# A change to a kernel

A Trainium2 kernel in raw Bass. Each change is traced through the code before it is run; then its result is given, and at the end why.

## The inputs

From the reference program:

~~~python
D_MODEL = 1024
BATCH = 1
SEQ = 1024
DEPTH = 1
HEAD_DIM = 64
FOX_HEADS = 8
DIL_GROUPS = ((128, 1), (512, 4), (2048, 16))
DIL_HEADS_PER_GROUP = 4
DIL_HEADS = DIL_HEADS_PER_GROUP * len(DIL_GROUPS)
D_FF = 4 * D_MODEL
ROPE_THETA = 500000.0
ROPE_DIM = HEAD_DIM // 4
Q_BLOCK = 128
EPS = 1e-6
NEG_INF = -1e30
FOX_W = FOX_HEADS * HEAD_DIM
DIL_W = DIL_HEADS * HEAD_DIM
DIL_OUT_W = DIL_HEADS_PER_GROUP * HEAD_DIM
IN_SPLIT_SIZES = (FOX_W, FOX_W, FOX_W, FOX_HEADS, DIL_W, DIL_W, DIL_W, D_MODEL, D_MODEL)
D_IN = sum(IN_SPLIT_SIZES)
kernel_name = 'hybrid_fox_dilated_gated_block'
_drawn_inputs = setup_inputs
def setup_inputs(seed: int = 0) -> dict:
    key = jax.random.key(seed)
    ks = jax.random.split(key, 12)
    f32 = jnp.float32
    def nrm(k, shape, fan_in):
        return jax.random.normal(k, shape, f32) * (fan_in ** -0.5)
    return {
        'x': jax.random.normal(ks[0], (BATCH, SEQ, D_MODEL), f32),
        'norm_attn_g': 1.0 + 0.02 * jax.random.normal(ks[1], (DEPTH, D_MODEL), f32),
        'w_in': nrm(ks[2], (DEPTH, D_MODEL, D_IN), D_MODEL),
        'b_forget': 2.0 + 0.5 * jax.random.normal(ks[3], (DEPTH, FOX_HEADS), f32),
        'w_branch_a': nrm(ks[4], (DEPTH, FOX_W, D_MODEL), FOX_W),
        'w_branch_b': nrm(ks[5], (DEPTH, DIL_OUT_W, D_MODEL), DIL_OUT_W),
        'w_out': nrm(ks[6], (DEPTH, D_MODEL, D_MODEL), D_MODEL),
        'norm_mlp_g': 1.0 + 0.02 * jax.random.normal(ks[7], (DEPTH, D_MODEL), f32),
        'w_up': nrm(ks[8], (DEPTH, D_MODEL, D_FF), D_MODEL),
        'w_down': nrm(ks[9], (DEPTH, D_FF, D_MODEL), D_FF),
        'norm_final_g': 1.0 + 0.02 * jax.random.normal(ks[10], (D_MODEL,), f32),
    }
def setup_inputs(seed=0):
    import zlib
    import numpy as np
    out = dict(_drawn_inputs(seed))
    spreads = {}
    factors = {'norm_attn_g': 6.822, 'norm_mlp_g': 8.932, 'norm_final_g': 8.483}
    for name, (base, spread) in spreads.items():
        noise = np.random.default_rng([zlib.crc32(name.encode()), seed]).standard_normal(out[name].shape)
        drawn = base * np.exp(spread * noise) if base else spread * noise
        out[name] = __import__('jax').numpy.asarray(drawn.astype(out[name].dtype))
    for name, factor in factors.items():
        out[name] = (out[name] * factor).astype(out[name].dtype)
    return out
~~~

## The kernel

This version passes the check below. Parts that the changes do not touch are left out, as marked.

~~~python
from contextlib import ExitStack
import concourse.bass as bass
from concourse import mybir
ALU = mybir.AluOpType
ACT = mybir.ActivationFunctionType
BF16 = mybir.dt.bfloat16
F32 = mybir.dt.float32
F32R = mybir.dt.float32r
AX_X = mybir.AxisListType.X
P = 128
D = 1024
S = 1024
KC = D // P
HD = 64
# ... lines 15 to 105 left out
    both = [j for j in keys[0] if j in keys[1]]
# ... lines 107 to 126 left out
    d = dil_of(t)
    if d in (None, 1):
        return ap[:, 2 * a * P:2 * (a + 1) * P]
    v = ap.rearrange("p (l r) -> p r l", r=d)
    return v[:, a, :] if d == 4 else v[:, 4 * a:4 * a + 4, :]
def pair_view(ap, t):
    return ap.rearrange("p (r l) -> p r l", r=4) if dil_of(t) == 16 else ap
def group_half(ap, t, half):
    d = dil_of(t) or 1
    if d == 1:
        return ap[:, half * HALF:(half + 1) * HALF]
    n = HALF // d
    return ap.rearrange("p (r l) -> p r l", r=d)[:, :, half * n:(half + 1) * n]
def after(eng, sem, n):
    if n > 0:
        eng.wait_ge(sem, n)
def build(nc, x, g_attn, w_in, b_forget, w_branch, w_out, g_mlp, w_up, w_down, g_final, rope, f_rows, r_rows, x_mid, hidden, out):
    w_in_v = w_in.rearrange("(k p) n -> p k n", p=P)
    w_br_v = w_branch.rearrange("(k p) n -> p k n", p=P)
    w_out_v = w_out.rearrange("(k p) n -> p k n", p=P)
    w_up_v = w_up.rearrange("(k p) n -> p k n", p=P)
    w_dn_v = w_down.rearrange("(c j e p) n -> p c e j n", j=2, e=2, p=P)
    x_t = x.rearrange("(t p) d -> p t d", p=P)
    out_t = out.rearrange("(t p) d -> p t d", p=P)
    with ExitStack() as ctx:
        def sb(name, shape, dt):
            return ctx.enter_context(nc.sbuf_tensor(name, shape, dt))
        def sem(name):
            return ctx.enter_context(nc.semaphore(name))
        base = nc.bump_sbuf(212 * 1024)[0]
        def at(name, shape, dt, kb):
            return nc.alloc_sbuf_tensor_at(name, shape, dt, offset=base + kb * 1024)
        hspl = at("hspl", [P, 2, KC, S], F32R, 0)
        work = at("work", [P, 12 * 1024], F32R, 64)
        keep = at("keep", [P, 8 * 1024], F32, 112)
        raw = [at(f"raw{i}", [P, 1024], F32, (148, 144)[i]) for i in range(2)]
        wsp = [at(f"wsp{i}", [P, 2, 1024], F32R, (160, 152)[i]) for i in range(2)]
        tmp = at("tmp", [P, 7, 1024], F32, 168)
        fbias = [at(f"fbias{i}", [P, 2, S], F32, 196 + 8 * i) for i in range(2)]
        q_fox = at("q_fox", [P, 2, 2, 2 * P], F32R, 192)
        probs_third = at("probs_third", [P, 2 * P], F32, 92)
        pt_odd = at("pt_odd", [P, 2048], F32R, 128)
        up_b = [at(f"up_b{j}", [P, 2, 4, HALF], F32R, 64 + 16 * j) for j in range(3)]
        up_t2 = at("up_t2", [P, 2, 4, HALF], F32, 96)
        up_t13 = [at(f"up_t13_{k}", [P, 2, 2, HALF], F32R, 8 * k) for k in range(4)]
        up_t4b = at("up_t4b", [P, 2, 2, 4, HALF], F32R, 32)
        HI_KB = ((184, 192, 200), (154, 158, 162))
        LO_KB = ((188, 196, 206), (144, 180, 148))
        a_hi_t = [[at(f"a_hi{s}_{b}", [P, 2 + b // 2, HALF], F32R, HI_KB[s][b]) for b in range(3)] for s in range(2)]
        a_lo_t = [[at(f"a_lo{s}_{b}", [P, 2 + b // 2, HALF], F32R, LO_KB[s][b]) for b in range(3)] for s in range(2)]
        a_raw_t = [[at(f"a_raw{s}_{b}", [P, 2 + b // 2, HALF], F32, LO_KB[s][b]) for b in range(3)] for s in range(2)]
        spare = [at(f"spare{i}", [P, 3, HALF], F32, 168 + 6 * i) for i in range(2)]
        FORM_KB = (64, 80, 96, 0, 16, 32, 48)
        dn_b = [at(f"dn_b{j}", [P, 2, 2, 2, HALF], F32R, FORM_KB[j]) for j in range(7)]
        dn_raw = [at(f"dn_raw{j}", [P, 2, 2, 2, HALF], F32, FORM_KB[j]) for j in range(7)]
        f_sq = at("f_sq", [P, 4, HALF], F32, FORM_KB[P1])
        f_acc = at("f_acc", [P, 1024], F32, FORM_KB[P6])
        f_g = at("f_g", [P, 1024], F32, FORM_KB[P6] + 4)
        y_tile = [at(f"y{i}", [P, 1024], F32, FORM_KB[(P2, P5, P7, P4)[i // 2]] + 4 * (i % 2))[:] for i in range(8)]
        ident = sb("ident", [P, P], F32)
        ident_b = sb("ident_b", [P, P], BF16)
        diag_b = sb("diag_b", [P, P], BF16)
        dil_bias = sb("dil_bias", [P, 3, P], F32)
        mean_w = sb("mean_w", [P, P], F32)
        spread_f = sb("spread_f", [P, 2, P], F32)
        spread = sb("spread", [P, 2, P], F32R)
        o_part = sb("o_part", [P, 2 * P], F32)
        inv_rows = sb("inv_rows", [P, P], F32)
        dil_stat = sb("dil_stat", [P, len(DILATIONS) * 8, 2, 4], F32)
        fox_stat = sb("fox_stat", [P, 2, STEPS * N_FOX], F32)
        rowinv = sb("rowinv", [P, STEPS * N_FOX], F32)
        xstat = sb("xstat", [P, KC], F32)
        xrstd = sb("xrstd", [P, KC], F32)
        ga_g = sb("ga_g", [P, KC], F32)
        gm_g = sb("gm_g", [P, KC], F32)
        warm_c = sb("warm_c", [P, 1], F32)
        eps_c = sb("eps_c", [P, 1], F32)
        bfor = sb("bfor", [P, 1], F32)
        PS = [ctx.enter_context(nc.psum_tensor(f"ps{i}", [P, 1024], F32)) for i in range(4)]
        k_st = [[work[:, (2 * b + h) * 1024:(2 * b + h + 1) * 1024] for h in range(2)] for b in range(2)]
        v_nat = work[:, 4 * 1024:6 * 1024].rearrange("p (t a d) -> p t a d", t=8, a=4)
        v_part = (v_nat[:, :, 0:4:3, :], v_nat[:, :, 1:3, :])
        q_dil = work[:, 6144:7168].rearrange("p (b s c) -> p b s c", b=2, s=2)
        def q_st(B):
            return (q_dil if B < BLOCKS * N_DIL else q_fox)[:, B % 2]
        def pt(B, part):
            if B < BLOCKS * N_DIL:
                a = 8192 + 2048 * (B % 2) + 1024 * part
                ap = work[:, a:a + 1024]
            elif B % 2:
                ap = work[:, 6144:8192] if part else pt_odd[:, :]
            else:
                ap = work[:, 8192 + 2048 * part:8192 + 2048 * (part + 1)]
            return ap.rearrange("p (j e c) -> p j e c", e=2, c=P)
        def pt_tiles(G, part, a, b):
            j = tiles_of(G)[0][0] - block_keys(G // 2)[0]
            return pt(G // 2, part)[:, j + a:j + b, G % 2, :]
        alpha_nat = work[:, 11264:11456].rearrange("p (g i s h) -> p g i s h", g=3, i=8, s=2)
        alpha_st = work[0:8, 8192:8192 + 3072].rearrange("p (g c) -> p g c", g=3)
        k_raw, v_raw = tmp[:, 4, :], tmp[:, 5, :]
        rope_c, rope_s = tmp[:, 0, :], tmp[:, 1, :]
        psc = [PS[0], PS[1]]
        def psp(u, g):
            return (PS[0] if u <= N_DIL and g % 2 else PS[3])[:, HALF:2 * HALF]
        pso = PS[3][:, 0:HALF]
        def o_bank(B):
            if B < BLOCKS * N_DIL:
                return PS[1][:, HALF:HALF + 2 * P] if B % 2 else pso[:, 0:2 * P]
            return pso[:, 0:2 * P]
        inv_bank = pso[0:STEPS, 2 * P:3 * P]
        def score_bias(G, n):
            t, s = divmod(G, STEPS)
            if t >= N_DIL:
                return fbias[t % 2][:, head_of(s), 0:n * P]
            if dil_of(t) == 16:
                return dil_bias[:, 2, :]
            return dil_bias[:, 2 - n:2, :].rearrange("p a c -> p (a c)")
        stat_nat = tmp[:, 1, 0:192].rearrange("p (w x c) -> p w x c", w=2, c=4)
        neg_nat, sum_nat = (tmp[:, 1, 96 * w:96 * w + 96].rearrange("p (g c) -> p g c", g=3) for w in range(2))
        mix_e = tmp[:, 1, 192:288].rearrange("p (g c) -> p g c", g=3)
        mix_r = tmp[:, 1, 288:384].rearrange("p (g c) -> p g c", g=3)
        top = tmp[:, 1, 384:416]
        lrow = [tmp[0:8, 0, :], tmp[0:8, 1, :], tmp[0:8, 3, :]]
        inv_wide = tmp[:, 5, :]
        def stat(G, w):
            t, s = divmod(G, STEPS)
            if t >= N_DIL:
                c = (t - N_DIL) * STEPS + head_of(s) * 8 + query_tile(s)
                return fox_stat[:, w, c:c + 1]
            c = t % 2 * 2 + head_of(s)
            return dil_stat[:, t // 2 * 8 + query_tile(s), w, c:c + 1]
        def q_raw(t):
            return tmp[:, 2 + t % 2, :]
        def probs(G):
            if G < STEPS * N_DIL:
                return probs_third[:, :] if G % 3 == 2 else tmp[:, 6, HALF + (G % 3) * 256:HALF + (G % 3 + 1) * 256]
            return tmp[:, G % 2, :]
        br_in = work[:, :].rearrange("p (s k c) -> p s k c", s=2, k=6)
        og = keep[:, 0:6144].rearrange("p (g c) -> p g c", g=3)
        ob = keep[:, 6144:8192]
        kp = keep[:, :].rearrange("p (k c) -> p k c", k=KC)
        gate0 = (tmp[:, 4, :], tmp[:, 2, :])
        def x_tile(i):
            return keep[:, i * 1024:(i + 1) * 1024]
        forget = [x_tile(i)[0:FOX_HEADS] for i in range(4, 8)]
        left, right = slice(0, HALF), slice(HALF, 2 * HALF)
        def ps_bank(i):
            return PS[i // 2][:, (i % 2) * HALF:(i % 2 + 1) * HALF]
        def bank_a(q):
            return ps_bank(q % 2)
        def bank_c(q):
            return ps_bank(2 + q % 4)
        def bank_b(q):
            return ps_bank(6 + q % 2 if q < UP else 6)
        def bank_e(q):
            return bank_c(q) if q < UP else ps_bank(7)
        def h_tile(k, e):
            return kp[:, k + 4 * e, :] if (k, e) != (3, 1) else tmp[:, 2, :]
        def form_place(j):
            return ((0, 0), (0, 1), (1, 0), (1, 1), (2, 0), (2, 1), (2, 2))[j]
        def a_part(n, j, part, k):
            b, i = form_place(j)
            cols = k * P if n < UP else k * 256 + n % 2 * P
            return (a_hi_t, a_lo_t)[part][form_of(n) % 2][b][:, i, cols:cols + P]
        def third_raw(q):
            return a_raw_t[q % 2][2] if q < 2 else spare[q % 2]
# ... lines 293 to 329 left out
        consts = sem("consts")
# ... lines 331 to 601 left out
                load_a(q, "a22")
                if n == UP - 1:
                    load_form(0, P6)
                if n >= 2:
                    store_t(n - 2)
                if n >= 1:
                    store_u21(n - 1)
                if n == UP - 1:
                    load_form(1, P1)
                    load_form(0, P2)
                sp.wait_ge(done, PRODUCT[n, P2])
                load_a(q, "a12")
                store_u11(n)
                if n == 3:
                    reload(0)
            load_form(1, P6)
            load_form(0, P5)
            load_form(0, P7)
            store_u22(UP - 1)
            sp.wait_ge(c12_ok, UP - 1)
            reload(2)
            load_form(0, P4)
            store_t(UP - 2)
            store_u21(UP - 1)
            sp.wait_ge(u11_out[0], 16 * (UP // 2))
            sp.wait_ge(u22_out[0], 16 * (UP // 2))
            reload(1)
            load_form(0, P3)
            sp.wait_ge(r12_ok, UP)
            reload(3)
            def load_unit(u):
                sp.wait_ge(a_lo, A_FORM[u - 2, 2])
                load_a(u, "a21")
                load_a(u, "a22")
                sp.wait_ge(done, last_use(u - 2, P1))
                load_a(u, "a11")
                sp.wait_ge(done, last_use(u - 2, P2))
                load_a(u, "a12")
            load_unit(UP + 2)
            sp.wait_ge(t_ok, 4 * UP - 1)
            sp.wait_ge(u11_out[1], 16 * (UP // 2))
            reload(4)
            store_t(UP - 1)
            sp.wait_ge(t3_out, 16 * UP)
            sp.wait_ge(u22_out[1], 16 * (UP // 2))
            reload(6)
            sp.wait_ge(t1_out, 16 * UP)
            sp.wait_ge(t2_out, 16 * UP)
            reload(5)
            sp.wait_ge(u21_out, 16 * UP)
            sp.wait_ge(t4_out, 16 * UP)
            reload(7)
            for j in (P2, P5, P7, P4, P3):
                load_form(1, j)
            for n in range(UP + 3, NB):
                c, pos = divmod(n - UP, 4)
                if pos % 2 and form_of(n) + 2 < N_FORM:
                    load_unit(form_of(n) + 2)
                if pos == 0 and c < 7:
                    for j in D_ORDER:
                        load_form(c + 1, j)
                if n == NB - 4:
                    sp.wait_ge(done, PRODUCT[NB - 5, P6])
                    sp.dma_start(f_g[:], g_final).then_inc(gfin_in, 16)
            for n, i in enumerate(Y_ORDER):
                sp.wait_ge(y_ok, n + 1)
                sp.dma_start(out_t[:, i, :], y_tile[i]).then_inc(y_out, 16)
            sp.wait_ge(y_out, 16 * 8)
        @block.gpsimd
        def _(pool):
            n = [0]
            def step(ins):
                n[0] += 1
                ins.then_inc(consts, 1)
            def settle():
                pool.wait_ge(consts, n[0])
            step(pool.memset(ident[:], 0.0))
            step(pool.memset(ident_b[:], 0.0))
            step(pool.memset(diag_b[:], 0.0))
            step(pool.memset(dil_bias[:], 0.0))
# ... lines 682 to 687 stand in the diff
                                        pattern=[[-1, P]], channel_multiplier=1))
            step(pool.affine_select(out=diag_b[:], in_=diag_b[:], compare_op=ALU.is_ge, fill=BIG,
                                    base=0, pattern=[[-1, P]], channel_multiplier=1))
            step(pool.affine_select(out=dil_bias[:, 0, :], in_=dil_bias[:, 0, :], compare_op=ALU.is_ge, fill=BIG,
                                    base=0, pattern=[[1, P]], channel_multiplier=-1))
            for m in (1, 2):
                step(pool.affine_select(out=dil_bias[:, m, :], in_=dil_bias[:, m, :], compare_op=ALU.is_ge, fill=BIG,
                                        base=0, pattern=[[-1, P]], channel_multiplier=1))
            settle()
            step(pool.affine_select(out=dil_bias[:, 2, 0:64], in_=dil_bias[:, 2, 0:64], compare_op=ALU.is_ge, fill=BIG,
                                    base=63, pattern=[[0, 64]], channel_multiplier=-1))
            sv = spread_f[:].rearrange("p a (h d) -> p a h d", h=2)
            for r in range(2):
# ... lines 701 to 707 stand in the diff
                for k in range(KC):
                    pe.wait_ge(ready, n0 + k + 1)
                    for half in range(2):
                        cols = slice(half * HALF, (half + 1) * HALF)
                        for n, (wp, mp) in enumerate(((0, 0), (0, 1), (1, 0))):
                            ins = pe.matmul(ps[:, cols], w(wp, k), mv(mp, k)[:, cols], start=(k == 0 and n == 0),
                                            stop=(k == KC - 1 and n == 2), skip_group_check=True)
                return ins
            def split_products(ps, w, mv, ks):
                ins = None
                for half in range(2):
                    cols = slice(half * HALF, (half + 1) * HALF)
                    for k in range(ks):
                        for n, (wp, mp) in enumerate(((0, 0), (0, 1), (1, 0))):
                            ins = pe.matmul(ps[:, cols], w(wp, k), mv(mp, k)[:, cols],
                                            start=(k == 0 and n == 0), stop=(k == ks - 1 and n == 2))
                return ins
            def w_of(c):
                return lambda part, k: wsp[c % 2][:, part, k * P:(k + 1) * P]
            def h_at(part, k):
                return hspl[:, part, k, :]
            pe.wait_ge(consts, N_CONST)
            for half in range(2):
                for c in range(KC):
                    n = half * KC + c
                    if c == 0:
                        pe.wait_ge(x_scaled, 4 * half + 4)
                    if n >= 4:
                        pe.wait_ge(xlo, n - 3)
                    bank = PS[(n % 4) // 2][:, (n % 2) * HALF:(n % 2 + 1) * HALF]
                    for t in range(4):
                        ins = pe.transpose(bank[:, t * P:(t + 1) * P], x_tile(4 * half + t)[:, c * P:(c + 1) * P], ident[:])
                    ins.then_inc(xt_done, 1)
                cols = slice(half * HALF, (half + 1) * HALF)
                if half == 0:
                    pe.wait_ge(w_lo, 1)
                for k in range(KC):
                    pe.wait_ge(xlo, 8 * half + k + 1)
                    for n, (wp, mp) in enumerate(((0, 0), (0, 1), (1, 0))):
                        ins = pe.matmul(PS[2][:, cols], w_of(0)(wp, k), hspl[:, mp, k, cols],
                                        start=(k == 0 and n == 0), stop=(k == KC - 1 and n == 2))
            ins.then_inc(w_used, 1)
            def project(u, g, a, b):
                c = CH0 + 3 * u + g // 2
                cols = slice((g % 2) * HALF, (g % 2 + 1) * HALF)
                if a == 0:
                    after(pe, raw_out, 6 * u + g - (1 if u <= N_DIL and g else 0))
                    pe.wait_ge(w_lo, c + 1)
                for n in range(a, b):
                    k, (wp, mp) = n // 3, ((0, 0), (0, 1), (1, 0))[n % 3]
                    ins = pe.matmul(psp(u, g), wsp[c % 2][:, wp, k * P:(k + 1) * P], hspl[:, mp, k, cols],
                                    start=(n == 0), stop=(n == 23), skip_group_check=True)
                if b == 24:
                    ins.then_inc(w_used if g % 2 else half_done, 1)
            def project_part(G, part):
                t, s = divmod(G, STEPS)
                if t < MIX:
                    for g, steps in enumerate(group_steps(t)):
                        if s in steps:
                            per = 24 // len(steps)
                            a = (s - steps[0]) * per
                            project(t + 1, g, a + per * part // 3, a + per * (part + 1) // 3)
            def scores(G):
                t, s = divmod(G, STEPS)
                h = head_of(s)
                tiles = tiles_of(G)
                if s in (0, 2):
                    pe.wait_ge(k_lo, 2 * t + h + 1)
                if G == STEPS * N_DIL + 1:
                    pe.wait_ge(spr_out, 6)
# ... lines 778 to 784 stand in the diff
                end = tiles[-1][0] + 1 - base
                for c0 in range(0, end, 4):
                    n = min(4, end - c0)
# ... lines 788 to 794 stand in the diff
                            ops.append((ident_b[:], diag_b[:], ps[:, a:a + P]))
                    for m, (lt, rh, oo) in enumerate(ops):
                        ins = pe.matmul(oo, lt, rh, start=(m == 0), stop=(m == len(ops) - 1), skip_group_check=True)
                ins.then_inc(qk_done, 1)
            def transposes(G):
                pe.wait_ge(exp_done, G + 1)
                if G % STEPS == 1:
                    pe.wait_ge(v_lo, 2 * (G // STEPS) + 2)
                for n, (a, b) in enumerate(units_of(G)):
                    u = units_before(G) + n
                    after(pe, pt_lo, u - 1)
                    for k in range(a, b):
                        ins = pe.transpose(PS[2][:, (u % 2) * HALF + (k - a) * P:(u % 2) * HALF + (k - a + 1) * P],
                                           probs(G)[:, k * P:(k + 1) * P], ident[:])
                    ins.then_inc(tr_done, 1)
            def inverse_rows(f):
                pe.wait_ge(inv_done, f + 1)
                pe.wait_ge(on_done, BLOCKS * (N_DIL + f + 1) - 1)
                pe.transpose(inv_bank, rowinv[:, f * STEPS:(f + 1) * STEPS], ident[:])
            def values(B):
                t, b = divmod(B, BLOCKS)
                pe.wait_ge(pt_lo, units_before(2 * B + 2))
                pe.wait_ge(v_lo, 2 * t + 2)
                after(pe, on_done, B if t >= N_DIL else B - 1)
                base, keys = block_keys(B)
                o = o_bank(B)
                for n, (j, es) in enumerate(keys):
                    cols = slice(es[0] * P, (es[-1] + 1) * P)
                    for part in range(2):
                        moving = pt(B, part)[:, j - base, es[0]:es[-1] + 1, :].rearrange("p e c -> p (e c)")
                        ins = pe.matmul(o[:, cols], v_nat[:, j, 2 * (b % 2):2 * (b % 2) + 2, :].rearrange("p a d -> p (a d)"),
                                        moving, start=(part == 0 and (n == 0 or len(keys[0][1]) == 1)),
                                        stop=(part == 1 and n == len(keys) - 1), skip_group_check=True)
                ins.then_inc(pv_done, 1)
            def value_transposes(t):
                pe.wait_ge(raw_out, 6 * t + 6)
                pe.wait_ge(pt_lo, units_before(STEPS * t + 1))
                for i in range(8):
                    ins = pe.transpose(PS[2][:, i * P:(i + 1) * P], v_raw[:, i * P:(i + 1) * P], ident[:])
                    if i % 4 == 3:
                        ins.then_inc(vt_done, 1)
            def mixer_steps(first, last):
                late = 0 if first else 1
                for G in range(first, last + 2 + late):
                    if G < last:
                        scores(G)
                    if G < last:
                        project_part(G, 0)
                    if first <= G - 1 - late < last:
                        transposes(G - 1 - late)
                    if G < last:
                        project_part(G, 1)
                    if G < last:
                        project_part(G, 2)
                    if (G - late) % 2 and first <= G - 3 - late < last:
                        if G % STEPS == 1 and first:
                            inverse_rows(G // STEPS - N_DIL - 1)
                        values((G - 3 - late) // 2)
                    if G % STEPS == 1 + late and G < last:
                        value_transposes(G // STEPS)
            for g in range(6):
                project(0, g, 0, 24)
            pe.wait_ge(fz_ok, 1)
            mixer_steps(0, STEPS * N_DIL)
            project(N_DIL + 1, 0, 0, 8)
            pe.wait_ge(exp_done, STEPS * N_DIL)
            pe.wait_ge(pt_lo, STEPS * N_DIL)
            pe.wait_ge(on_done, BLOCKS * N_DIL)
            for g in range(3):
                for i in range(8):
                    ins = pe.transpose(PS[g][0:8, i * P:(i + 1) * P],
                                       dil_stat[:, 8 * g + i, :, :].rearrange("p w c -> p (w c)"), ident[:])
                ins.then_inc(lt_done, 1)
            project(N_DIL + 1, 0, 8, 16)
            for g in range(3):
                pe.wait_ge(lt_out[g], 1)
                for i in range(8):
                    ins = pe.transpose(pso[:, g * 64 + i * 8:g * 64 + i * 8 + 8], lrow[g][:, i * P:(i + 1) * P],
                                       ident[0:8, 0:8])
            ins.then_inc(ln_done, 1)
# ... lines 875 to 884 left out
            for n in range(6):
# ... lines 886 to 892 left out
                for half in range(2):
                    cols = slice(half * HALF, (half + 1) * HALF)
# ... lines 895 to 940 left out
            for n in range(KC):
# ... lines 942 to 952 left out
                else:
                    for k in range(KC):
                        for half in range(2):
                            cols = slice(half * HALF, (half + 1) * HALF)
# ... lines 957 to 1051 left out
        def _(act):
# ... lines 1053 to 1093 left out
            act.wait_ge(consts, N_CONST)
# ... lines 1095 to 1121 left out
            def k_stack(u, h):
# ... lines 1123 to 1127 left out
                act.copy(k_st[u % 2][h][row:row + 64], k_raw[row:row + 64]).then_inc(k_hi, 1)
            def query_hi(B, n):
# ... lines 1130 to 1137 left out
                cols = slice(b // 2 * 2 * P, (b // 2 + 1) * 2 * P)
# ... lines 1139 to 1459 left out
            for part, cols in enumerate((slice(4, 8), slice(0, 4))):
# ... lines 1461 to 1463 left out
        def _(dve):
# ... lines 1465 to 1471 left out
            def split_lo(c, half=None):
                cols = slice(0, 1024) if half is None else slice(half * HALF, (half + 1) * HALF)
# ... lines 1474 to 1478 left out
            for half in range(2):
                h4 = slice(4 * half, 4 * half + 4)
# ... lines 1481 to 1492 left out
                for c in range(KC):
# ... lines 1494 to 1496 left out
                    cols = slice(half * HALF, (half + 1) * HALF)
# ... lines 1498 to 1512 left out
            dve.wait_ge(consts, N_CONST)
# ... lines 1514 to 1532 left out
            def k_stack(u, h):
                row = 64 * h
                dve.wait_ge(k_hi, 2 * u + h + 1)
                dve.tensor_tensor(k_st[u % 2][h][64 - row:P - row], k_raw[row:row + 64],
                                  k_st[u % 2][h][row:row + 64].bitcast(F32), ALU.subtract).then_inc(k_lo, 1)
            def query_lo(B):
                t, b = divmod(B, BLOCKS)
                row = 64 * (b % 2)
                cols = slice(b // 2 * 2 * P, (b // 2 + 1) * 2 * P)
# ... lines 1542 to 1565 left out
                    dve.tensor_tensor(pt_tiles(G, 1, a, b),
                                      PS[2][:, (u % 2) * HALF:(u % 2) * HALF + (b - a) * P].rearrange("p (j c) -> p j c", c=P),
                                      pt_tiles(G, 0, a, b).bitcast(F32), ALU.subtract).then_inc(pt_lo, 1)
            def inverses(f):
                dve.wait_ge(exp_done, STEPS * (N_DIL + f + 1))
                cols = slice(f * STEPS, (f + 1) * STEPS)
                dve.reciprocal(rowinv[:, cols], fox_stat[:, 1, cols]).then_inc(inv_done, 1)
            def outs(B):
                t, b = divmod(B, BLOCKS)
                row = 64 * (b % 2)
                dst = og[:, t // 2, (t % 2) * 1024:(t % 2 + 1) * 1024] if t < N_DIL else keep[:, (t - N_DIL) * 1024:(t - N_DIL + 1) * 1024]
                dve.wait_ge(op_done, B + 1)
                dve.tensor_tensor(pair_tokens(dst[row:row + 64], t, b // 2), pair_view(o_bank(B)[row:row + 64, :], t),
                                  pair_view(o_part[row:row + 64, :], t), ALU.add).then_inc(on_done, 1)
            def merge(n):
                g, pair = divmod(n, 2)
                dst = ob[:, pair * 1024:(pair + 1) * 1024]
                other = og[:, 0, pair * 1024:(pair + 1) * 1024] if g == 0 else dst
                dve.wait_ge(spr_out, 6)
                if g:
                    dve.wait_ge(comb_ok, pair + 1)
                dve.tensor_tensor(dst, other, og[:, g + 1, pair * 1024:(pair + 1) * 1024], ALU.add).then_inc(comb_ok, 1)
            def normalise(f):
                dve.wait_ge(inv_in, 32 * (f + 1))
                dve.wait_ge(on_done, BLOCKS * (N_DIL + f + 1))
                o = keep[:, f * 1024:(f + 1) * 1024]
                dve.tensor_tensor(o, o, inv_wide, ALU.mult).then_inc(norm_ok, 1)
            def side_work(G):
                t, s = divmod(G, STEPS)
                u = t + 1
                jobs = []
                if t == MIX - 1 and s == 10:
                    jobs += [lambda: split_lo(CH0 + 3 * t + 5, 0), lambda: split_lo(CH0 + 3 * t + 5, 1)]
                first = t == N_DIL
                for s0, s1, c in ((-1, -1, 3 * t + 4) if first else (3, 4, 3 * t + 4),
                                  (3, 3, 3 * t + 5) if first else (8, 8, 3 * t + 5), (14, 14, 3 * t + 6)):
                    if u < MIX or c == 3 * t + 4:
                        jobs += [lambda c=c: split_lo(CH0 + c, 0)] if s == s0 else []
                        jobs += [lambda c=c: split_lo(CH0 + c, 1)] if s == s1 else []
                if u < MIX and s in (9, 15):
                    jobs.append(lambda: k_stack(u, (s - 9) // 6))
                if t == N_DIL and s in (0, 1):
                    jobs += [lambda: merge(2 * s), lambda: merge(2 * s + 1)]
                if t > N_DIL and s == 11:
                    jobs.append(lambda: normalise(t - N_DIL - 1))
                if u < N_DIL:
                    jobs += [lambda n=n: rotate(u, n // 8, n // 4 % 2, n % 4) for n in ROTATE_OPS.get(s, ())]
                return jobs
            def mixer_steps(first, last):
                late = 0 if first else 1
                for G in range(first, last + 3 + late):
                    t, s = divmod(G, STEPS)
                    if (G - late) % 2 == 0 and first <= G - 4 - late < last:
                        outs((G - 4 - late) // 2)
                    jobs = side_work(G) if G < last else []
                    if G < last:
                        maxes(G)
                    for job in jobs[:1]:
                        job()
                    if first <= G - 1 - late < last:
                        probs_lo(G - 1 - late)
                        if first and G > first and s == 0:
                            inverses(t - N_DIL - 1)
                    if G < last and G % 2 == 0 and G // 2 + 1 < BLOCKS * MIX:
                        query_lo(G // 2 + 1)
                    if s == 1 + late and G < last:
                        values_lo(t)
                    for job in jobs[1:]:
                        job()
            for n in range(8):
                rotate(0, 0, n // 4, n % 4)
            split_lo(3)
            k_stack(0, 0)
            k_stack(0, 1)
            for n in range(8):
                rotate(0, 1, n // 4, n % 4)
            split_lo(4)
            query_lo(0)
            mixer_steps(0, STEPS * N_DIL)
            for g in (0, 2):
# ... lines 1646 to 1651 stand in the diff
            for g in range(3):
                ins = dve.tensor_tensor(mix_e[:, g, :], top, neg_nat[:, g, :], ALU.subtract)
            ins.then_inc(lsub_ok, 1)
            dve.wait_ge(lexp_ok, 1)
            link(dve.tensor_tensor(mix_r, mix_e, sum_nat, ALU.mult))
            link(dve.tensor_tensor(top, mix_r[:, 0, :], mix_r[:, 1, :], ALU.add))
            link(dve.tensor_tensor(top, top, mix_r[:, 2, :], ALU.add))
            link(dve.reciprocal(top, top))
            for g in range(3):
                ins = dve.tensor_tensor(mix_e[:, g, :], mix_e[:, g, :], top, ALU.mult)
            ins.then_inc(alpha_f, 1)
            dve.wait_ge(alpha_f, 1)
            dve.wait_ge(alpha_hi, 1)
            dve.tensor_tensor(alpha_nat[:, :, :, 1, :], mix_e.rearrange("p g (i h) -> p g i h", i=8),
                              alpha_nat[:, :, :, 0, :].bitcast(F32), ALU.subtract).then_inc(alpha_lo, 1)
            dve.wait_ge(at_done, 3)
            dve.tensor_copy(alpha_st[:, 0, :], PS[0][0:8, :]).then_inc(alpha_row[0], 1)
            dve.wait_ge(on_done, BLOCKS * N_DIL)
            for n in range(6):
                g, pair = divmod(n, 2)
                dve.wait_ge(spr_done, n + 1)
                own = og[:, g, pair * 1024:(pair + 1) * 1024]
                dve.tensor_tensor(own, PS[pair][:], own, ALU.mult).then_inc(spr_out, 1)
            mixer_steps(STEPS * N_DIL, STEPS * MIX)
            for n, k in enumerate(BR_ORDER):
                src = keep[:, k * 1024:(k + 1) * 1024] if k < 4 else ob[:, (k - 4) * 1024:(k - 3) * 1024]
                if k == N_FOX - 1:
                    normalise(k)
                dve.wait_ge(br_hi, n + 1)
                dve.tensor_tensor(br_in[:, 1, k, :], src, br_in[:, 0, k, :].bitcast(F32), ALU.subtract).then_inc(br_lo, 1)
            C = CH0 + 3 * MIX
            split_lo(C + 3)
            for n in range(2, 6):
                if n in (3, 5):
                    m = n // 4
                    pair = (gate0, (tmp[:, 0, :], tmp[:, 1, :]))[m]
                    dve.wait_ge(w_used, C + n + 1)
                    dve.wait_ge(sig_ok, 2 * m + 2 + PRIME)
                    for a in range(2):
                        dve.tensor_tensor(pair[a], pair[a], PS[2 + a][:], ALU.mult).then_inc(gmul, 1)
                    dve.wait_ge(gmul, 2 * m + 2 + PRIME)
                    dve.tensor_tensor(kp[:, m, :], pair[0], pair[1], ALU.add).then_inc(mixed_ok, 1)
                split_lo(C + n + 2)
            def mixed_lo(c):
                dve.wait_ge(m_hi, c + 1)
                dve.tensor_tensor(hspl[:, 1, c, :], kp[:, c, :], hspl[:, 0, c, :].bitcast(F32), ALU.subtract).then_inc(m_lo, 1)
            def gates(it, last):
                for n in range(6):
                    m, j = divmod(n, 3)
                    c = CH0 + 3 * MIX + n
                    if last and n == 5:
                        for k in range(KC - 1):
                            mixed_lo(k)
                    if j == 2:
                        dve.wait_ge(w_used, it * 6 + (c + 1))
                        for a in range(2):
                            dve.wait_ge(sig_ok, it * 4 + (2 * m + a + 1) + PRIME)
                            dve.tensor_tensor(tmp[:, a, :], tmp[:, a, :], PS[2 + a][:], ALU.mult).then_inc(gmul, 1)
                        dve.wait_ge(gmul, it * 4 + (2 * m + 2) + PRIME)
                        a0 = it * 2048 + m * 1024
                        dve.tensor_tensor(keep[:, a0:a0 + 1024] if last else keep[:, bass.ds(a0, 1024)], tmp[:, 0, :], tmp[:, 1, :],
                                          ALU.add).then_inc(mixed_ok, 1)
                    dve.wait_ge(w_hi, it * 6 + (c + 3))
                    dve.tensor_tensor(wsp[c % 2][:, 1, :], raw[c % 2][:, :], wsp[c % 2][:, 0, :].bitcast(F32),
                                      ALU.subtract).then_inc(w_lo, 1)
            with dve.Fori(1, N_GATE // 2 - 1) as it:
                gates(it, False)
            gates(N_GATE // 2 - 1, True)
            mixed_lo(KC - 1)
            def add(out, a, b, op=ALU.add):
                return dve.tensor_tensor(out, a, b, op)
            def sums(q, ops=(1, 2, 3, 4)):
                a = {x: a_block(q, x) for x in ("a11", "a12", "a21", "a22", "s1", "s2", "s3", "s4")}
                for i in ops:
                    if i == 1:
                        dve.wait_ge(a_in[q % 4], 64 * (q // 4 + 1))
                        if q >= 2:
                            dve.wait_ge(done, last_use(q - 2, P5))
                        elif q == 1:
                            dve.wait_ge(xct_done, KC)
# ... lines 1732 to 2033 left out
            for part, tiles in enumerate(((4, 5), (6, 7, 0, 1, 2, 3))):
                cols = (slice(4, 8), slice(0, 4))[part]
# ... lines 2036 to 2045 left out
def kernel(**inputs):
# ... lines 2047 to 2055 left out
    for h in range(2):
        for part in range(2):
            rows = slice(h * HD + part * half, h * HD + (part + 1) * half)
            rope[rows, 0] = np.cos(ang)
            rope[rows, 1] = np.sin(ang) * (1.0 if part else -1.0)
# ... lines 2061 to 2084 left out
~~~

## The check

Each version is built for the chip and then run in the instruction-level simulator with its race detector on. The run must end, and the outputs must be finite and agree with the reference within bounds. A version can fail by a data race, a semaphore race, a deadlock, NaN or inf, wrong values, a read of memory that it has not written, or a refusal by the build. The simulator fills memory that was never written with NaN and refuses most reads of bytes that still belong to an earlier tile. The race detector takes semaphore waits and drains, with what follows from them, as order. Queue order serves between TensorE's matmuls and transposes, except in the row-tile case below; on another engine it does not order a compute instruction's write after an earlier compute instruction's read, whatever the distance. It also counts as data races, when nothing orders them, two engines on one PSUM bank and 32-partition quadrant, reads included; two matmuls from different row tiles of one tiling mode into one bank and quadrant; and two Pool instructions in which different Q7 cores both read or both write the same 16 partitions, the cores being counted from each operand's start partition. A wait on an engine's compute instruction covers its earlier compute instructions. Most reads of SBUF or PSUM bytes last written under another tensor's name are refused, padding included.

## Change 1, to the kernel above

~~~diff
--- before.py
+++ after.py
@@ -682,6 +682,8 @@
             step(pool.memset(mean_w[:], 1.0 / D))
             step(pool.memset(eps_c[:], EPS))
             step(pool.memset(spread_f[:], 0.0))
+            step(pool.memset(q_dil[:, :, 1, :].bitcast(F32), 0.0))
+            step(pool.memset(q_fox[:, 0, 1, :].bitcast(F32), 0.0))
             settle()
             for m in (ident, ident_b):
                 step(pool.affine_select(out=m[:], in_=m[:], compare_op=ALU.not_equal, fill=1.0, base=0,
@@ -701,7 +703,7 @@
                 settle()
                 step(pool.affine_select(out=sv, in_=sv, compare_op=ALU.not_equal, fill=1.0, base=-4 * r,
                                         pattern=[[-2, 2], [-1, 2], [0, HD]], channel_multiplier=1))
-        N_CONST = 7 + 6 + 1 + 2
+        N_CONST = 7 + 2 + 6 + 1 + 2
         @block.tensor
         def _(pe):
             def products_by_chunk(ps, w, mv, ready, n0):
@@ -778,7 +780,6 @@
                 pe.wait_ge(q_hi, 2 * (G // 2) + 2)
                 pe.wait_ge(q_lo, G // 2 + 1)
                 after(pe, exp_done, G - 1)
-                rows = slice(64 * h, 64 * h + 64)
                 query = q_st(G // 2)[:, :, G % 2 * P:(G % 2 + 1) * P]
                 ps = psc[G % 2]
                 base = tiles[0][0]
@@ -788,7 +789,7 @@
                     o = ps[:, c0 * P:(c0 + n) * P]
                     kc = slice((base + c0) * P, (base + c0 + n) * P)
                     ops = [(query[:, 0, :], k_st[t % 2][h][:, kc], o),
-                           (query[rows, 1, :], k_st[t % 2][h][rows, kc], o)]
+                           (query[:, 1, :], k_st[t % 2][h][:, kc], o)]
                     for j, mask in tiles:
                         if mask and c0 <= j - base < c0 + n:
                             a = (j - base) * P
@@ -1646,6 +1647,7 @@
                 to_natural(g, lambda dst, src: dve.tensor_copy(dst, src), dve)
             split_lo(CH0 + 3 * N_DIL + 4)
             dve.wait_ge(ln_done, 1)
+            dve.memset(q_fox[0:64, 1, 1, :].bitcast(F32), 0.0)
             link(dve.tensor_copy(stat_nat, pso[:, 0:192].rearrange("p (x w c) -> p w x c", w=2, c=4)))
             link(dve.tensor_tensor(top, neg_nat[:, 0, :], neg_nat[:, 1, :], ALU.min))
             link(dve.tensor_tensor(top, top, neg_nat[:, 2, :], ALU.min))
~~~

### Trace

1. Hunks in order.
 - Pool memsets `q_dil[:, :, 1, :]` and `q_fox[:, 0, 1, :]` to zero through an F32 view.
 - `N_CONST` gains 2.
 - `rows` is dropped in `scores`.
 - The low-query product takes all 128 rows of query and `k_st`.
 - DVE memsets `q_fox[0:64, 1, 1, :]` after `ln_done`.

2. Count of `consts`. The memsets are ident, ident_b, diag_b, dil_bias, mean_w, eps_c and spread_f, seven in all, plus two. Each goes through `step`, and the constant becomes 7 + 2 + 6 + 1 + 2 = 18. `settle` uses the running `n[0]`, so it follows automatically. The count agrees.

3. Does the wider contraction compute the same sum? `k_stack` places k high at rows 64h to 64h+63 and k low in the other 64. The old low product was q low times k high on `rows`. The new one adds q part 1 in the other half times k low, which is zero only if that half of q is zero. In `query_lo`, `row = 64 * (b % 2)`. The buffer is `B % 2` and B = t·BLOCKS + b. Score pairs take `G // 2`, and `s in (0, 2)` waits for both heads, so BLOCKS is 8 with STEPS 16, and parity of B equals parity of b. Buffer 0 always has live rows 0–63 and buffer 1 rows 64–127. Blocks 0, 1, 24 and 47 keep that pairing, so a zero half is not overwritten by the printed row selection.

4. Are all needed halves zeroed? q_dil: both buffers, all rows. q_fox buffer 0: all rows. q_fox buffer 1: rows 0–63, exactly its dead half. Coverage is complete.

5. Do the zeros of q_dil survive? It is work columns 6144–7167, at 88–92 KiB. Dilated pt begins at 8192, `v_nat` ends at 6144, and `probs_third` starts at 92 KiB. The odd Fox `pt` takes 6144:8192 after q_dil has finished. These printed views leave it alone in the dilated phase.

6. Do the zeros of q_fox survive? `tmp` spans 168–196 KiB, so `tmp[:, 6, :]` is 192–196 KiB, the same bytes as q_fox. Buffer 0 part 1 is 193–194 KiB, or columns 256–511. Buffer 1 part 1 is 195–196 KiB, or columns 768–1023. Dilated `probs` writes columns 512–1023 only, hitting buffer 1; hence its later memset. Does anything write columns 256–511 after the Pool memset? None of the printed views `k_raw`, `v_raw`, `q_raw`, `rope_c`, `lrow`, `mix_e` touches `tmp[:, 6]`. The body of `rotate` and the startup work are left out; a scratch there would put tmp bytes under the zeros. That cannot be settled from printed lines.

7. Is the DVE memset ordered after old probabilities? `ln_done` is raised by a PE transpose following every dilated probability transpose on that queue, and PE waited for `exp_done` at STEPS·N_DIL. PE reads and ACT writes at 194–196 KiB are therefore finished. Could the memset race with the first Fox queries? `query_lo` for the first odd Fox block runs on DVE inside the later `mixer_steps` and writes rows 64–127, disjoint from the memset's 0–63; ACT's `query_hi` is awaited for part 0. `scores` waits for `q_lo` at G // 2 + 1, a later DVE instruction, which covers the memset.

8. Buffer 0 is needed earlier: the dilated loop already performs `query_lo` for the first Fox block, since its bound is BLOCKS·MIX. PE waited `consts` before any transpose, so the Pool zeros are ordered before the read.

9. Operand legality. The memsets target SBUF and use a 4-byte view; zero is exact in any reading. Query and key slices now both start at partition 0 with 128 rows, so these low products no longer use a separate row tile. The start flag remains on the high product, so PSUM accumulation is unchanged, consistent with the Trainium skill's PSUM page, where later matmuls add where bits are set. Whether the builder demands a rounded producer for F32R operands is something the Trainium skill does not say.

10. Forecast: parity, coverage, counts and ordering hold on printed lines. The riskiest new access is the PE read of `q_fox[64:128, 0, 1, :]`, whose zeros must outlive the dilated phase. The line `probs_third[:, :] if G % 3 == 2 else tmp[:, 6, HALF + ...` keeps probabilities off it; only an omitted scratch could overturn this. A pass is more likely than not, narrowly.

Verdict before the run: it passes the check (chance of passing: 54 in 100).

### Result

The version passed the check. It also gave the right result on a Trainium2 chip.

## Why change 1 passed

A near version failed with a data race:

~~~text
RaceCondition: Serialization hazard (Pool instruction with Q7 core 4 writing SBUF partitions 64-79 then Pool instruction with Q7 core 0 writing SBUF partitions 64-79): the earlier instruction is Pool instruction #11 and engine Pool is only synchronized with Pool instructions through #4 when the current instruction issues; two Q7 cores both reading, or both writing, the same 16 SBUF partitions at the same time can corrupt data and hang the Pool engine (seen on trn2 hardware). Make the Pool engine wait for the earlier instruction's completion before it issues the current one.
Earlier instruction:
[cut]
~~~

From that version to this one:

~~~diff
--- before.py
+++ after.py
@@ -208,6 +208,4 @@
         v_part = (v_nat[:, :, 0:4:3, :], v_nat[:, :, 1:3, :])
         q_dil = work[:, 6144:7168].rearrange("p (b s c) -> p b s c", b=2, s=2)
-        def zero_rows(q, h):
-            return q[64 - 64 * h:128 - 64 * h, h, 1, :].bitcast(F32)
         def q_st(B):
             return (q_dil if B < BLOCKS * N_DIL else q_fox)[:, B % 2]
@@ -685,7 +683,6 @@
             step(pool.memset(eps_c[:], EPS))
             step(pool.memset(spread_f[:], 0.0))
-            step(pool.memset(zero_rows(q_dil, 0), 0.0))
-            step(pool.memset(zero_rows(q_dil, 1), 0.0))
-            step(pool.memset(zero_rows(q_fox, 0), 0.0))
+            step(pool.memset(q_dil[:, :, 1, :].bitcast(F32), 0.0))
+            step(pool.memset(q_fox[:, 0, 1, :].bitcast(F32), 0.0))
             settle()
             for m in (ident, ident_b):
@@ -707,5 +704,5 @@
                 step(pool.affine_select(out=sv, in_=sv, compare_op=ALU.not_equal, fill=1.0, base=-4 * r,
                                         pattern=[[-2, 2], [-1, 2], [0, HD]], channel_multiplier=1))
-        N_CONST = 7 + 3 + 6 + 1 + 2
+        N_CONST = 7 + 2 + 6 + 1 + 2
         @block.tensor
         def _(pe):
@@ -1651,5 +1648,5 @@
             split_lo(CH0 + 3 * N_DIL + 4)
             dve.wait_ge(ln_done, 1)
-            dve.memset(zero_rows(q_fox, 1), 0.0)
+            dve.memset(q_fox[0:64, 1, 1, :].bitcast(F32), 0.0)
             link(dve.tensor_copy(stat_nat, pso[:, 0:192].rearrange("p (x w c) -> p w x c", w=2, c=4)))
             link(dve.tensor_tensor(top, neg_nat[:, 0, :], neg_nat[:, 1, :], ALU.min))
~~~

The place that could break most easily is the set of added Pool memsets. They run before the first `settle()` call with no wait among them.

In the near version `zero_rows(q, h)` gives `q[64 - 64 * h:128 - 64 * h, h, 1, :]`, so h = 0 starts at partition 64 and h = 1 at partition 0. Two statements decide the case: the check counts Q7 cores from each operand's start partition, and the message says that two cores writing the same 16 partitions without a wait is a hazard. For a start at 64, core 0 writes 64–79; for a start at 0 over all 128 partitions, core 4 writes them. The later instruction is likely one of the start-64 memsets, and #11 likely an earlier full-height memset; the message does not name the pair.

This version writes `q_dil[:, :, 1, :]` and `q_fox[:, 0, 1, :]`, both from partition 0, so each core keeps its own 16 partitions across the group. The half-height memset `q_fox[0:64, 1, 1, :]` runs on `dve`, which has no Q7 cores.

The values hold because the half of q low that meets k low is zero: `row = 64 * (b % 2)` keeps live rows apart from it.

The trace in hindsight. The pass was foreseen through steps 3, 4 and 7: pairing of halves, coverage of zeros, order of the later memset. The risk that the near version shows was missed: no step compares the start partitions of neighbouring Pool memsets, and step 9 checks operands only for space, dtype and row tile.

Step 6 rested on left-out lines (the body of `rotate` and startup work). The run settles that doubt as far as the checked output goes, and settles step 9's doubt about a float32 memset feeding F32R operands: the build accepted it and the chip result was right.

To carry over. When Pool instructions are added with no wait between them, compare the start partition of each written operand with its neighbours', because the Q7 cores are counted from that start.
